# A change to a kernel

A Trainium2 kernel in raw Bass. Each change is traced through the code before it is run; then its result is given, and at the end why.

## The inputs

From the reference program:

~~~python
D_MODEL = 1024
BATCH = 1
SEQ = 256
DEPTH = 2
GRID_W = 64
CTX_LEN = 256
N_MIXERS = 2
N_HEADS = 16
HEAD_DIM = D_MODEL // N_HEADS
NA_KH = 8
NA_KW = 16
NA_QCB = NA_KW
NA_KCB = 2 * NA_KW
WA_KV_HEADS = 4
WA_GROUPS = N_HEADS // WA_KV_HEADS
WA_WINDOW = 128
WA_BLOCK = 128
D_FF = 2816
FFN_RES = 0.5
ROPE_BASE = 10000.0
N_MOD = 9
ALPHA = (2 * DEPTH) ** 0.25
BETA = (8 * DEPTH) ** -0.25
LN_EPS = 1e-5
NEG_INF = -1e30
N_NA_LAYERS = (DEPTH + 1) // 2
N_WA_LAYERS = DEPTH // 2
SGU_HEADS = 4
SGU_HEAD_DIM = 64
SGU_W = SGU_HEADS * SGU_HEAD_DIM
CHUNK = 128
FNET_GROUPS = 4
FNET_GROUP_DIM = 64
FNET_W = FNET_GROUPS * FNET_GROUP_DIM
MLA_HEADS = 4
QK_NOPE_DIM = 128
QK_ROPE_DIM = 64
QK_DIM = QK_NOPE_DIM + QK_ROPE_DIM
V_DIM = 128
Q_LORA = 256
KV_LORA = 128
MLA_W = MLA_HEADS * V_DIM
Q_BLOCK = 128
ROPE_THETA = 10000.0
OFF_U = 0
OFF_V = OFF_U + SGU_W
OFF_F = OFF_V + SGU_W
OFF_Q = OFF_F + FNET_W
OFF_KV = OFF_Q + Q_LORA
OFF_KR = OFF_KV + KV_LORA
N_EXPERTS = 16
EPS = 1e-6
def setup_inputs(seed=0):
    out = dict(first_inputs(seed))
    for name, value in second_inputs(seed + 1).items():
        if name != "x":
            out[name + "_2"] = value
    return out
def setup_inputs(seed=0):
    import zlib
    import numpy as np
    out = dict(_drawn_inputs(seed))
    spreads = {}
    factors = {'ctx': 3.528,
     'b_mod': 7.356,
     'na_rpb': 8.0,
     'wa_sinks': 8.0,
     'ctx_2': 3.392,
     'b_ada_2': 4.233,
     'sgu_norm_2': 8.0,
     'b_sgu_2': 8.0,
     'q_lora_norm_2': 8.0,
     'kv_lora_norm_2': 8.0,
     'q_norm_2': 8.0,
     'k_norm_2': 8.0}
    for name, (base, spread) in spreads.items():
        noise = np.random.default_rng([zlib.crc32(name.encode()), seed]).standard_normal(out[name].shape)
        drawn = base * np.exp(spread * noise) if base else spread * noise
        out[name] = __import__('jax').numpy.asarray(drawn.astype(out[name].dtype))
    for name, factor in factors.items():
        out[name] = (out[name] * factor).astype(out[name].dtype)
    return out
~~~

## The kernel

This version passes the check below. Parts that the changes do not touch are left out, as marked.

~~~python
from contextlib import ExitStack, contextmanager
import numpy as np
import concourse.bass as bass
from concourse import mybir
F32 = mybir.dt.float32
F32R = mybir.dt.float32r
ALU = mybir.AluOpType
ACT = mybir.ActivationFunctionType
AXX = mybir.AxisListType.X
ds = bass.ds
P = 128
D = 1024
KD = D // P
S = 256
C = 256
T = S + C
LAT, CTX = slice(0, S), slice(S, T)
GROUPS = (LAT, CTX)
DEPTH = 2
# ... lines 20 to 22 left out
GRID_W = 64
ROWS = S // GRID_W
HEADS = 16
HD = 64
NA_KH, NA_KW = 8, 16
RPB_PAD = 48
RPB_W = 2 * NA_KW - 1 + 2 * RPB_PAD
# ... lines 30 to 108 left out
class Counts:
    def __init__(self, sems, start=()):
        self.sems, self.n, self.var, self.last = sems, dict(start), {}, None
    def sem(self, key):
        return self.sems[key.split(":")[0]]
    def value(self, key, more=0):
        return self.n.get(key, 0) + self.var.get(key, 0) + more
    def next(self, key, k=1):
        self.n[key] = self.n.get(key, 0) + k
        return self.sem(key), self.value(key)
    def peek(self, key, more=0):
        return self.sem(key), self.value(key, more)
    def filled(self, b):
        return self.sems[f"bank_ready{b}"], self.value(f"bank_read{b}")
    def mark(self, key, k=1):
        self.last = self.next(key, k)
        return self.last[0], k
    @contextmanager
    def loop(self, eng, reps, strides):
# ... lines 128 to 131 left out
        before = dict(self.n)
        with eng.Fori(0, reps) as i:
            self.var = {key: i * k for key, k in strides.items()}
            yield i
            self.settle(eng)
        self.var = {}
        for key, n in self.n.items():
            grown = n - before.get(key, 0)
            assert grown == strides.get(key, 0), (key, grown)
            self.n[key] = before.get(key, 0) + grown * reps
    def settle(self, eng):
        if self.last is not None:
            eng.wait_ge(*self.last)
        self.last = None
SEMS = (
    [f"raw_full{r}" for r in range(RING)]
    + ["hi_ready", "split_ready", "units_done"]
    + [f"bank_ready{b}" for b in range(8)]
# ... lines 150 to 156 stand in the diff
       "slots_ready", "slots_used", "est_hi", "est_ready", "gate_low", "gate_in", "gate_ready", "up_low", "hid_ready", "hidT_hi",
       "y_low", "y_stored", "y_free", "y_loaded"]
)
FIRST_BLOCKS = 6
RIDERS = (12, 18, 12, 12)
def ffn_loops(blocks):
    yield "up", 0, 0, 1, None
    done = 0
    for half, (_, nf) in enumerate(HALVES):
        for kind, first, reps in (("up", 1 - half, nf // 2), ("down", 0, KD // 2)):
            take = min(blocks - done, reps - first)
            if take:
                yield kind, half, first, take, done
                done += take
            if reps - first > take:
                yield kind, half, first + take, reps - first - take, None
N_LOADS = DEPTH + 4 + 2 + 1 + 2 + 1 + 6 + 4
def build(nc, a, out):
# ... lines 175 to 189 left out
    xhi = new("xhi", [P, KD, T], F32R)
    xlo = new("xlo", [P, KD, T], F32R)
# ... lines 192 to 198 left out
    tmp = new("tmp", [P, 4, T])
# ... lines 200 to 202 left out
    eps_ln, eps_rms = small[:, 61:62], small[:, 62:63]
    sinks, nsinks = small[:, 8:24], small[:, 24:40]
    KB = 1024
# ... lines 206 to 222 left out
    px = at("px", [P, 10, T], F32, big)
    vtok = at("vtok", [P, 4, 2 * P], F32, big + 20 * KB)
    fd = at("fd", [P, 4, 4 * P], F32, big + 24 * KB)
    wsT = at("wsT", [P, 4, P], F32, big + 32 * KB)
    qn = at("qn", [P, 4, T], F32, big + 20 * KB)
    qr = at("qr", [P, 2, T], F32, big + 28 * KB)
    kn = at("kn", [P, 4, T], F32, big + 32 * KB)
    kr = at("kr", [P, 2, T], F32, big + 40 * KB)
    vt = at("vt", [P, 4, T], F32, big + 44 * KB)
    sq = at("sq", [P, 6, T], F32, big + 52 * KB)
# ... lines 233 to 254 left out
    def tab(name, *cols):
        at0, w = lay[name]
        return tables[:, at0:at0 + w] if not cols else tables[:, at0 + cols[0]:at0 + cols[1]]
    def v(name, i=0, n=None):
        tile, row, cnt = VEC[name]
        return vec[:, tile, row + i:row + i + (cnt - i if n is None else n)]
# ... lines 261 to 264 left out
    with ExitStack() as ctx:
        s = {name: ctx.enter_context(nc.semaphore(name)) for name in SEMS}
        bank = [ctx.enter_context(nc.psum_tensor(f"bank{b}", [P, T], F32)) for b in range(8)]
        block = ctx.enter_context(nc.Block())
        BANKS = {f"bank_read{b}": 1 for b in range(8)}
        def heads_pair_plan(wa, buf=0):
            items, pvs, outs = [], {}, {}
            group = 0
            for qq in range(2 if wa else 1):
                for e in range(2):
                    rows = slice(e * HD, (e + 1) * HD)
                    for g in range(1 if wa else 2):
                        for tt in range(2):
                            t = 2 * g + tt
                            items.append(dict(
                                nk=4 if g == 0 else 2, key0=0 if g == 0 else S,
                                ops=[(qS[rows, qq, t * P:(t + 1) * P], kS[rows, 0 if g == 0 else S:T])],
                                bias=(None if g else (tab("ident"), tab("wa_mask", tt * S, (tt + 1) * S)) if wa
# ... lines 283 to 301 left out
        def mla_plan(ctx_too):
            items, pvs, outs = [], {}, {}
            group = 0
            for hh in range(MLA_HEADS):
                rows = slice(hh % 2 * HD, hh % 2 * HD + HD)
# ... lines 307 to 326 left out
        def _(sp):
            n = Counts(s)
            unit_no = [0]
            def unit(src, width):
# ... lines 331 to 334 left out
                dst = raw[:, slot, 0:kt * cols].rearrange("p (k c) -> p k c", k=kt)
# ... lines 336 to 343 left out
            def up_down(w_in, w_out, blocks, w, first):
# ... lines 345 to 347 left out
                for kind, half, start, reps, m in ffn_loops(blocks):
                    f0, nf = HALVES[half]
                    with n.loop(sp, reps, dict(split_ready=4 if m is None else 8)) as i:
                        for q in range(4):
                            if m is not None:
                                unit(view[q][:, :, ds(i * 512 + (first + m) * 512, 512)], 1024)
                            if kind == "up":
                                f, part = q // 2, q % 2
                                unit(wi[:, :, ds(i * 256 + ((f0 + 2 * start + f) * P + part * FF), P)], 1024)
                            else:
                                d, part = q // 2, q % 2
# ... lines 359 to 370 left out
            for name in ("c", "c_ctx", "c_2", "c_ctx_2"):
                tile, row, cnt = VEC[name]
                src = a[name] if name in ("c_ctx", "c_ctx_2") else a[name][0]
# ... lines 374 to 438 left out
        def _(pe):
# ... lines 440 to 444 left out
            def acquire(b):
                pe.wait_ge(*n.next(f"bank_read{b}:free"))
            def evacuated(b):
                pe.wait_ge(*n.peek(f"bank_read{b}:free", 1))
# ... lines 449 to 519 left out
            def up_down(cols, blocks):
                before = input_tiles()
                for kind, half, start, reps, m in ffn_loops(blocks):
# ... lines 523 to 528 left out
                    with n.loop(pe, reps, loop):
# ... lines 530 to 534 left out
                        for q in range(4):
# ... lines 536 to 540 left out
                            else:
                                b, part = q // 2, q % 2
# ... lines 543 to 571 left out
            def attend(plan, where=BLOCK1, out_bank=7, started=None, coming=()):
                items, pvs, outs, out_cols = plan
                prob, pT, values, out_hi, out_lo = where
                def score(m):
# ... lines 576 to 586 left out
                    mm.then_inc(s[f"bank_ready{b}"], 1)
# ... lines 588 to 591 left out
                for m, it in enumerate(items):
# ... lines 593 to 600 left out
                    for pv in pvs.get(m, ()):
# ... lines 602 to 605 left out
                        rows, cols = pv["out"]
# ... lines 607 to 609 left out
                        if pv["done"]:
                            mm.then_inc(s[f"bank_ready{out_bank}"], 1)
# ... lines 612 to 621 left out
            mm.then_inc(s["bank_ready4"], 1)
            for k in range(KD):
# ... lines 624 to 627 left out
                mm.then_inc(s[f"bank_ready{b}"], 1)
            pe.wait_ge(*n.next("cond_ready"))
            for l in range(DEPTH):
                ctx_too = l < DEPTH - 1
# ... lines 632 to 652 left out
                else:
                    four = [(0, slice(0, T)), (1, slice(0, T)), (2, LAT), (3, LAT)]
                    def key_head(coming):
# ... lines 656 to 661 left out
                        for j, (b, x) in enumerate(((0, kS[:, LAT]), (2, qS[:, 0, LAT]), (3, qS[:, 1, LAT]))):
# ... lines 663 to 665 left out
                            pe.matmul(bank[rb][:, LAT], tab("rot"), x, start=True, stop=True).then_inc(s[f"bank_ready{rb}"], 1)
                        pe.wait_ge(*n.next("q_ready", 3))
                        pe.wait_ge(*n.peek("bank_read6:free", 1))
# ... lines 669 to 673 left out
                    loop = {"split_ready:use": 4, "bank_read0:free": 1, "bank_read1:free": 1, "bank_read2:free": 1,
                            "bank_read3:free": 1, "bank_read4:free": 4 + 2, "bank_read5:free": 4 + 1, "bank_read6:free": 8 + 1,
                            "bank_read7:free": 2, "p_ready": 8, "q_ready": 3}
# ... lines 677 to 680 left out
                layer_norm(cols)
                up_down(cols, RIDERS[2 * l + 1])
                layer_norm(cols)
            def small_product(b, pairs, o=slice(0, T), rows=slice(0, P), acq=True, ready=True):
                if acq:
                    acquire(b)
                for j, (lhs, rhs) in enumerate(pairs):
                    mm = pe.matmul(bank[b][rows, o], lhs, rhs, start=(j == 0), stop=(j == len(pairs) - 1), skip_group_check=True)
                if ready:
                    mm.then_inc(s[f"bank_ready{b}"], 1)
            def rms_stat(cols):
                acquire(5)
                for k in range(KD):
# ... lines 694 to 699 stand in the diff
                acquire(b)
                for t in range(2):
                    mm = pe.transpose(bank[b][:, t * P:(t + 1) * P], xtok[:, t, k * P:(k + 1) * P], tab("ident"))
                mm.then_inc(s[f"bank_ready{b}"], 1)
            for l in range(DEPTH):
                ctx_too = l < DEPTH - 1
# ... lines 706 to 735 stand in the diff
                    if tt == 0:
                        evacuated(5)
                    for i in range(2):
                        o = bank[b][:, i * S:(i + 1) * S]
# ... lines 740 to 764 stand in the diff
                    for e in range(2):
                        c0 = (2 * i + e) * QK_DIM + QK_NOPE
                        small_product(6 + i, [(wuq[:, k, c0:c0 + QK_ROPE], px[:, 6 + k, cols]) for k in range(2)], cols,
                                      slice(e * HD, (e + 1) * HD), e == 0, e == 1)
                for hh in range(4):
                    small_product(6 + hh % 2, [(wukv[:, hh * S:hh * S + P], px[:, 8, :])])
                for tt in range(4):
                    v_cols = wukv[:, :].rearrange("p (h c) -> p h c", c=S)[:, :, P:S]
                    small_product(6 + tt % 2, [(px[:, 8, tt * P:(tt + 1) * P], v_cols)])
# ... lines 774 to 784 stand in the diff
                attend(mla_plan(ctx_too), BLOCK2)
                for k in range(4):
                    pe.wait_ge(*n.next("x_ready"))
                evacuated(7)
                with n.loop(pe, 2, {"split_ready:use": 4, **{f"bank_read{b}:free": 1 for b in range(4)}}):
                    for b in range(4):
                        acquire(b)
                        product(b, unit(), KD, 0, xhi, xlo, cols, True, True)
                rms_stat(cols)
                pe.wait_ge(*n.next("moe_in_ready", KD))
                small_product(4, [(wr[:, k, :], hm[:, k, cols]) for k in range(KD)], cols, slice(0, N_EXP))
                for tt in tts:
                    for half in range(2):
                        b = 6 + half
                        acquire(b)
                        for j in range(4):
                            mm = pe.transpose(bank[b][:, j * P:(j + 1) * P], hm[:, half * 4 + j, tt * P:(tt + 1) * P], tab("ident"))
                        mm.then_inc(s[f"bank_ready{b}"], 1)
                    if tt == 0:
                        evacuated(4)
# ... lines 805 to 808 left out
                pe.wait_ge(*n.next("softmax_in"))
# ... lines 810 to 812 left out
                mm.then_inc(s["bank_ready4"], 1)
# ... lines 814 to 824 left out
                for g in range(len(tts) // 2):
                    for c2 in range(2):
# ... lines 827 to 832 left out
                        mm.then_inc(s[f"bank_ready{b}"], 1)
# ... lines 834 to 842 left out
                def turn():
# ... lines 844 to 848 left out
                    mm.then_inc(s["bank_ready4"], 1)
# ... lines 850 to 871 left out
                pe.wait_ge(*n.next("y_loaded", 16 * 2 * len(tts)))
                for k in range(KD):
# ... lines 874 to 879 left out
                    mm.then_inc(s[f"bank_ready{b}"], 1)
            pe.wait_ge(*n.next("h_ready", 7))
            for t in range(2):
                for half in range(2):
# ... lines 884 to 888 left out
                    mm.then_inc(s[f"bank_ready{b}"], 1)
        @block.scalar
        def _(act):
# ... lines 892 to 894 left out
            def own():
                if n.last is not None:
                    act.wait_ge(*n.last)
            def passed():
                act.sem_inc(s["act_passed"], 1)
            def split():
# ... lines 901 to 907 left out
                act.activation(whi[:, slot, :], raw[:, slot, :], ACT.Copy).then_inc(*n.mark("hi_ready"))
# ... lines 909 to 915 left out
            def condition(name):
                tile, row, cnt = VEC[name]
                src = vec[:, tile, row:row + 2 * KD].rearrange("p (g k) -> p k g", g=2)
                own()
                act.activation(cs[:, :, :], src, ACT.Silu).then_inc(*n.mark("cs_ready"))
# ... lines 921 to 965 left out
            def layer_norm(cols):
# ... lines 967 to 970 left out
                act.wait_ge(*n.filled(5))
                act.activation(tmp[:, 0, cols], bank[5][:, cols], ACT.Sqrt, bias=eps_ln).then_inc(*n.mark("bank_read5"))
# ... lines 973 to 979 left out
            def attend(plan, out_tile, where=BLOCK1, out_bank=7, after=lambda m: None):
                items, pvs, outs, out_cols = plan
                prob, pT, values, out_hi, out_lo = where
                def exp(m):
# ... lines 984 to 990 left out
                    if it["sink"]:
                        own()
                        passed()
                        act.activation(small[:, 4 + m % 2:5 + m % 2], sinks[:, ds(it["qhead"] + out_tile(0) * 2, 1)], ACT.Exp,
                                       bias=small[:, m % 2:m % 2 + 1]).then_inc(*n.mark("sink_exp"))
                exp(0)
                exp(1)
                for m, it in enumerate(items):
                    act.wait_ge(*n.filled(6))
                    src = bank[6][:, 0:it["nk"] * P].rearrange("p (k q) -> p k q", q=P)
                    act.activation(pT[:, it["pg"], 0:it["nk"], it["tt"] * P:(it["tt"] + 1) * P], src, ACT.Copy)\
                        .then_inc(*n.mark("bank_read6"))
# ... lines 1003 to 1005 left out
                    for qq in outs.get(m, ()):
                        act.wait_ge(*n.filled(out_bank))
# ... lines 1008 to 1024 left out
            for l in range(DEPTH):
                ctx_too = l < DEPTH - 1
# ... lines 1027 to 1036 left out
                if l == 0:
                    units(3)
                    for pair in range(KD):
                        more = pair < KD - 1
                        act.activation(qS[:, 0, :], bank[0][:, :], ACT.Copy, scale=HD ** -0.5).then_inc(*n.mark("bank_read0"))
                        n.next("bank_read1")
                        act.activation(vF[:, :], bank[2][:, :], ACT.Copy).then_inc(*n.mark("bank_read2"))
# ... lines 1044 to 1047 left out
                else:
                    def key_head(i, k):
                        act.activation(kS[:, :], bank[0][:, :], ACT.Copy).then_inc(*n.mark("bank_read0"))
                        act.activation(vF[:, :], bank[1][:, :], ACT.Copy).then_inc(*n.mark("bank_read1"))
# ... lines 1052 to 1072 left out
            def rms_stat(cols):
                act.wait_ge(*n.next("h_ready"))
                for k in range(KD):
                    act.activation(hm[:, k, cols], h[:, k, cols], ACT.Square).then_inc(*n.mark("squared"))
                act.wait_ge(*n.filled(5))
                act.activation(tmp[:, 0, cols], bank[5][:, cols], ACT.Sqrt, bias=eps_rms).then_inc(*n.mark("bank_read5"))
            def square(j, x, c):
                act.activation(sq[:, j, c], x, ACT.Square).then_inc(*n.mark("squared"))
            def root(b, j, c):
                act.wait_ge(*n.filled(b))
                act.activation(tmp[:, j, c], bank[b][:, c], ACT.Sqrt, bias=eps_rms).then_inc(*n.mark(f"bank_read{b}"))
            def copy(b, dst, src):
                act.wait_ge(*n.filled(b))
                act.activation(dst, src, ACT.Copy).then_inc(*n.mark(f"bank_read{b}"))
            n.next("h_ready", 7)
            for b in (4, 5):
                n.next(f"bank_read{b}", 4)
            for l in range(DEPTH):
                ctx_too = l < DEPTH - 1
                cols = slice(0, T) if ctx_too else LAT
                tts = range(4 if ctx_too else 2)
                rms_stat(slice(0, T))
                input_of(hm, None, lambda k, g: mcol(2 + l, 0, k, g), slice(0, T))
                for j in range(10):
                    units(1)
                    c = cols if j < 8 else slice(0, T)
                    act.activation(px[:, j, c], bank[j % 4][:, c], ACT.Gelu_apprx_tanh if j < 4 else ACT.Copy)\
                        .then_inc(*n.mark(f"bank_read{j % 4}"))
                own()
# ... lines 1102 to 1121 stand in the diff
                    copy(6 + i, qr[:, i, cols], bank[6 + i][:, cols])
                for b in (6, 7):
                    n.next(f"bank_read{b}", 4)
                own()
                for hh in range(4):
# ... lines 1127 to 1143 stand in the diff
                        units(1)
                        n.next(f"bank_read{b}")
                rms_stat(cols)
                input_of(hm, None, lambda k, g: mcol(2 + l, 3, k, g), cols, False)
                n.next("bank_read4")
                for tt in tts:
                    for b in (6, 7):
                        copy(b, htok[:, tt, (b - 6) * 512:(b - 5) * 512], bank[b][:, :])
                    if tt == 0:
                        n.next("bank_read5")
                act.wait_ge(*n.next("logits_moved"))
                nt = len(tts)
                act.activation(aff[:, 0:nt, :], aff[:, 0:nt, :], ACT.Exp).then_inc(*n.mark("softmax_exp"))
                for b in (4, 5):
                    n.next(f"bank_read{b}")
                for g in range(nt // 2):
                    for k in range(KD):
                        b = 4 + k % 4
                        if k % 2:
                            copy(b, xsT[:, k, :, g * CAP:(g + 1) * CAP], bank[b][:, :].rearrange("p (e s) -> p e s", s=CAP))
# ... lines 1164 to 1168 left out
                def tokens(e):
                    passed()
                    act.activation(est[:, :, 0:64].unsqueeze(2), xsT[:, :, ds(e, 1), :], ACT.Copy).then_inc(*n.mark("est_hi"))
                def hidden_high():
                    act.wait_ge(*n.filled(4))
# ... lines 1174 to 1176 left out
                def gate(turned):
                    units(4)
                    act.activation(tmp[0:64, 0, :], bank[0][64:P, :], ACT.Copy).then_inc(*n.mark("gate_low"))
                    n.next("bank_read0")
                    act.wait_ge(*n.next("gate_in"))
                    act.activation(tmp[0:64, 1, :], tmp[0:64, 1, :], ACT.Silu).then_inc(*n.mark("gate_ready"))
                    if turned:
                        hidden_high()
                def up():
                    units(4)
                    act.activation(tmp[0:64, 2, :], bank[1][64:P, :], ACT.Copy).then_inc(*n.mark("up_low"))
                    n.next("bank_read1")
                def down():
                    units(4)
                    act.wait_ge(*n.next("y_free"))
                    for half in range(2):
                        act.activation(ysb[0:64, half * 512:(half + 1) * 512], bank[2 + half][64:P, :], ACT.Copy).then_inc(*n.mark("y_low"))
# ... lines 1194 to 1219 left out
        def _(dve):
# ... lines 1221 to 1223 left out
            dve.sem_inc(s["split_ready"], RING)
            def own():
                if n.last is not None:
                    dve.wait_ge(*n.last)
# ... lines 1228 to 1248 left out
            def mod_columns(b, m, j):
                dve.wait_ge(*n.filled(b))
# ... lines 1251 to 1260 left out
            def finish_mods(m, first, blocks, bias, plus_one=(), halved=()):
# ... lines 1262 to 1264 left out
                dve.tensor_tensor(x, x, b.unsqueeze(2).broadcast_to([P, 4 * blocks, 2]), ALU.add).then_inc(*n.mark("dve"))
# ... lines 1266 to 1270 left out
            def low(k):
                dve.wait_ge(*n.next("xhi_ready"))
                dve.tensor_tensor(xlo[:, k, :], hm[:, k, :], xhi[:, k, :].bitcast(F32), ALU.subtract).then_inc(*n.mark("x_ready"))
# ... lines 1274 to 1332 left out
                            dve.tensor_tensor(lo, x, hi.bitcast(F32), ALU.subtract).then_inc(*n.mark("hidden_ready"))
# ... lines 1334 to 1336 left out
                dve.sem_inc(*n.mark("h_ready"))
            def layer_norm(cols, l, j, then=None, finish=None):
# ... lines 1339 to 1341 left out
                dve.tensor_copy(tmp[:, 1, cols], bank[4][:, cols]).then_inc(*n.mark("bank_read4"))
# ... lines 1343 to 1348 left out
                if then:
                    m, shift, scale = then
                    bias = v("ln_b", i, KD).unsqueeze(2).broadcast_to([P, KD, 2])
# ... lines 1352 to 1383 left out
            def attend(plan, out_tile, where=BLOCK1, out_bank=7, started=None, after=lambda m: None):
# ... lines 1385 to 1397 left out
                def normalise(m):
# ... lines 1399 to 1406 left out
                    dve.reciprocal(total, total).then_inc(*n.mark("dve"))
                    own()
                    x = prob[:, m % 2, 0:it["nk"] * P]
                    dve.tensor_scalar(x, x, total, None, ALU.mult).then_inc(*n.mark("p_ready"))
# ... lines 1411 to 1426 left out
            def rotate(b, x):
                dve.wait_ge(*n.filled(b))
                own()
                dve.tensor_tensor(tmp[:, 1, LAT], bank[b][:, LAT], tab("sin"), ALU.mult).then_inc(*n.mark(f"bank_read{b}"))
                own()
                dve.tensor_tensor(x, x, tab("cos"), ALU.mult).then_inc(*n.mark("dve"))
                own()
                dve.tensor_tensor(x, x, tmp[:, 1, LAT], ALU.add).then_inc(*n.mark("q_ready"))
            def out_projection(cols, m):
# ... lines 1436 to 1444 left out
                dve.sem_inc(*n.mark("h_ready"))
            dve.memset(cond[:, :, :].bitcast(F32), 0.0).then_inc(*n.mark("dve"))
            dve.memset(eps_ln, LN_EPS).then_inc(*n.mark("dve"))
            dve.memset(eps_rms, RMS_EPS).then_inc(*n.mark("dve"))
            dve.wait_ge(*n.filled(4))
            own()
            dve.tensor_copy(vec[:, :, :], bank[4][:, :].rearrange("p (j c) -> p j c", c=P)).then_inc(*n.mark("bank_read4"))
            own()
            dve.tensor_scalar(nsinks[:, :], sinks[:, :], -1.0, None, ALU.mult).then_inc(*n.mark("vec_ready"))
            for k in range(KD):
                b = 5 + k % 2
                dve.wait_ge(*n.filled(b))
# ... lines 1457 to 1462 left out
            for l in range(DEPTH):
                ctx_too = l < DEPTH - 1
# ... lines 1465 to 1476 left out
                if l == 0:
                    units(3)
                    for pair in range(KD):
# ... lines 1480 to 1483 left out
                        def values():
                            dve.wait_ge(*n.filled(6))
                            dve.tensor_copy(vS[:, :, :], bank[6][:, :].rearrange("p (t c) -> p t c", c=P)).then_inc(*n.mark("bank_read6"))
# ... lines 1487 to 1489 left out
                else:
                    def key_head(i, k):
                        for b in range(4):
                            n.next(f"bank_read{b}")
                        dve.wait_ge(*n.filled(6))
                        own()
                        dve.tensor_copy(vS[:, :, 0:HD], bank[6][:, :].rearrange("p (t c) -> p t c", c=P)[:, :, 0:HD])\
                            .then_inc(*n.mark("bank_read6"))
# ... lines 1498 to 1518 left out
            def rms_modulate(m, scale, cols, split_too):
                own()
                dve.sem_inc(*n.mark("h_ready"))
                groups = [(g, c) for g, c in enumerate(GROUPS) if c.start < cols.stop]
                dve.wait_ge(*n.next("bank_read5"))
                own()
                dve.reciprocal(tmp[:, 1, cols], tmp[:, 0, cols]).then_inc(*n.mark("dve"))
                own()
                def scaled(k):
                    for g, c in groups:
                        dve.scalar_tensor_tensor(hm[:, k, c], h[:, k, c], mcol(m, scale, k, g), tmp[:, 1, c], ALU.mult, ALU.mult)\
                            .then_inc(*n.mark("scaled" if (g, c) == groups[-1] else "dve"))
                if split_too:
                    scaled_and_low(scaled)
                else:
                    for k in range(KD):
                        scaled(k)
            def copy(b, dst, src, key=None):
                dve.wait_ge(*n.filled(b))
                own()
                dve.tensor_copy(dst, src).then_inc(*n.mark(key or f"bank_read{b}"))
# ... lines 1540 to 1546 stand in the diff
            for name in ("qn", "qr"):
                own()
                dve.tensor_scalar(v(name), v(name), QK_DIM ** -0.5, None, ALU.mult).then_inc(*n.mark("dve"))
            own()
            dve.sem_inc(*n.mark("h_ready"))
            for k in range(KD):
                b = 4 + k % 2
                copy(b, h[:, k, CTX], bank[b][:, 0:S])
            for l in range(DEPTH):
                ctx_too = l < DEPTH - 1
                cols = slice(0, T) if ctx_too else LAT
                tts = range(4 if ctx_too else 2)
                nt = len(tts)
                rms_modulate(2 + l, 1, slice(0, T), True)
# ... lines 1561 to 1577 stand in the diff
                    for i in range(2):
# ... lines 1579 to 1619 stand in the diff
                more = 1 if ctx_too else 0
                with n.loop(dve, 2, strides(dve=4 * more, **{f"bank_read{b}": 1 for b in range(4)})) as i:
                    for b in range(4):
                        units(1)
                        residual(b, 2 + l, 2, i * 4 + b, cols)
                rms_modulate(2 + l, 4, cols, False)
                copy(4, tmp[0:N_EXP, 0, cols], bank[4][0:N_EXP, cols])
                copy(5, aff[:, 0:nt, :], bank[5][:, 0:nt * N_EXP].rearrange("p (t e) -> p t e", e=N_EXP))
                for b in (6, 7):
                    n.next(f"bank_read{b}", nt)
                A = aff[:, 0:nt, :]
                peak, total = pos[:, 0, 0:nt], pos[:, 1, 0:nt]
                own()
                dve.tensor_reduce(peak, A, AXX, ALU.max).then_inc(*n.mark("dve"))
                own()
                dve.tensor_tensor(A, A, peak.unsqueeze(2).broadcast_to([P, nt, N_EXP]), ALU.subtract).then_inc(*n.mark("logits_moved"))
                dve.wait_ge(*n.next("softmax_exp"))
                dve.tensor_reduce(total, A, AXX, ALU.add).then_inc(*n.mark("dve"))
                own()
                dve.reciprocal(total, total).then_inc(*n.mark("dve"))
                own()
                dve.tensor_tensor(A, A, total.unsqueeze(2).broadcast_to([P, nt, N_EXP]), ALU.mult).then_inc(*n.mark("softmax_in"))
                copy(4, tmp[0:N_EXP, 1, cols], bank[4][0:N_EXP, cols])
                for g in range(nt // 2):
# ... lines 1644 to 1656 left out
                    dve.tensor_tensor(place, place, taken, ALU.mult).then_inc(*n.mark("dve"))
# ... lines 1658 to 1660 left out
                for tt in tts:
                    own()
                    dve.tensor_tensor(oh[:, tt, :, :], pos[:, tt, :].unsqueeze(2).broadcast_to([P, N_EXP, CAP]),
                                      tab("slots").unsqueeze(1).broadcast_to([P, N_EXP, CAP]), ALU.is_equal).then_inc(*n.mark("dve"))
# ... lines 1665 to 1681 left out
                dve.sem_inc(*n.mark("slots_used"))
# ... lines 1683 to 1686 left out
                def hidden_low():
                    dve.wait_ge(*n.next("hidT_hi"))
                    dve.tensor_tensor(hidT[:, :, 64:P], bank[4][:, 0:256].rearrange("p (j c) -> p j c", c=64),
                                      hidT[:, :, 0:64].bitcast(F32), ALU.subtract).then_inc(*n.mark("bank_read4"))
                def gate(turned):
# ... lines 1692 to 1694 left out
                    dve.tensor_tensor(tmp[0:64, 1, :], bank[0][0:64, :], tmp[0:64, 0, :], ALU.add).then_inc(*n.mark("bank_read0"))
                    own()
                    dve.sem_inc(*n.mark("gate_in"))
                    if turned:
                        hidden_low()
                def up():
                    units(4)
                    dve.wait_ge(*n.next("up_low"))
                    dve.tensor_tensor(tmp[0:64, 2, :], bank[1][0:64, :], tmp[0:64, 2, :], ALU.add).then_inc(*n.mark("bank_read1"))
                    dve.wait_ge(*n.next("gate_ready"))
                    own()
                    dve.tensor_tensor(hid[0:64, :], tmp[0:64, 1, :], tmp[0:64, 2, :], ALU.mult).then_inc(*n.mark("hid_ready"))
                def down():
# ... lines 1708 to 1713 left out
                    dve.sem_inc(*n.mark("slots_used"))
# ... lines 1715 to 1732 left out
                for k in range(KD):
                    b = 4 + k % 4
                    dve.wait_ge(*n.filled(b))
                    residual(b, 2 + l, 5, k, cols)
                own()
                dve.sem_inc(*n.mark("h_ready"))
            for t in range(2):
                for half in range(2):
                    b = 4 + half
                    dve.wait_ge(*n.filled(b))
# ... lines 1743 to 1745 left out
            dve.sem_inc(*n.mark("out_ready"))
        @block.gpsimd
        def _(pool):
# ... lines 1749 to 1751 left out
            pool.wait_ge(*n.next("x_ready", 2 * KD))
            n.next("bank_read7", RIDERS[0])
            rpb = a["rpb"]
            with n.loop(pool, 2, dict(bank_read7=4, bias_loaded=8 * 64, bias_ready=8)) as i:
                for f in range(4):
                    pool.wait_ge(*n.peek("bank_read7", -1))
                    for e in range(2):
                        for t in range(2):
                            for r2 in range(2):
# ... lines 1761 to 1763 left out
                                rows = rpb[ds(head, 1), row0:row0 + ROWS, 0:GRID_W]
                                src = bass.AP(rpb.tensor, rows.offset, [[1, GRID_W], [RPB_W, ROWS], [1, GRID_W]])
# ... lines 1766 to 1816 left out
~~~

## The check

Each version is built for the chip and then run in the instruction-level simulator with its race detector on. The run must end, and the outputs must be finite and agree with the reference within bounds. A version can fail by a data race, a semaphore race, a deadlock, NaN or inf, wrong values, a read of memory that it has not written, or a refusal by the build. The simulator fills memory that was never written with NaN and refuses most reads of bytes that still belong to an earlier tile.

## Change 1, to the kernel above

~~~diff
--- before.py
+++ after.py
@@ -150,7 +150,7 @@
     + [f"bank_read{b}" for b in range(8)]
     + ["act", "dve", "pe_passed", "act_passed",
        "zeroed", "inputs_loaded", "vec_ready", "cs_ready", "cond_ready", "mod_ready",
-       "out_ready", "hm_ready", "scaled", "xhi_ready", "x_ready", "hidden_ready", "h_ready",
+       "out_ready", "hm_ready", "scaled", "inverse_ready", "xhi_ready", "x_ready", "hidden_ready", "h_ready",
        "centered", "squared", "max_ready", "p_ready", "ao_hi", "stored",
        "bias_loaded", "bias_ready", "sink_ready", "sink_exp",
        "small_loaded", "ctx_loaded", "moe_in_ready", "norm_ready", "q_ready", "ya_ready", "logits_moved", "softmax_in", "softmax_exp",
@@ -694,6 +694,8 @@
                     pe.wait_ge(*n.next("squared"))
                     mm = pe.matmul(bank[5][:, cols], tab("mean_d"), hm[:, k, cols], start=(k == 0), stop=(k == KD - 1))
                 mm.then_inc(s["bank_ready5"], 1)
+            def row_of(part):
+                return tab("ident")[:, 32 * part:32 * part + 1].broadcast_to([P, P])
             pe.wait_ge(*n.next("ctx_loaded", 16))
             for k in range(KD):
                 b = 4 + k % 2
@@ -706,30 +708,53 @@
                 cols = slice(0, T) if ctx_too else LAT
                 tts = range(4 if ctx_too else 2)
                 rms_stat(slice(0, T))
+                def fourier(i):
+                    b = 4 + i
+                    for g in range(len(tts) // 2):
+                        for part in range(2):
+                            for t in range(2):
+                                mm = pe.matmul(bank[b][:, g * S:(g + 1) * S], fd[:, 2 * g + t, i * S + part * P:i * S + (part + 1) * P],
+                                               tab("dft_n", (2 * part + t) * S, (2 * part + t + 1) * S),
+                                               start=(part + t == 0), stop=(part + t == 2), skip_group_check=True)
+                    mm.then_inc(s[f"bank_ready{b}"], 1)
                 first_products(range(3), cols, input_tiles())
                 for j in range(3, 10):
                     acquire(j % 4)
                     product(j % 4, unit(), KD, 0, xhi, xlo, cols if j < 8 else slice(0, T), True, True)
                 pe.wait_ge(*n.next("small_loaded", 5 * 16))
-                for b, tiles, m in ((4, 2, "mean_256"), (5, 2, "mean_256"), (6, 1, "mean_128")):
-                    c = slice(0, T) if b == 6 else cols
-                    acquire(b)
+                acquire(4)
+                for part, (tiles, m) in enumerate(((2, "mean_256"), (2, "mean_256"), (1, "mean_128"))):
+                    c = slice(0, T) if part == 2 else cols
                     for j in range(tiles):
                         pe.wait_ge(*n.next("squared"))
-                        mm = pe.matmul(bank[b][:, c], tab(m), sq[:, 2 * (b - 4) + j, c], start=(j == 0), stop=(j == tiles - 1))
-                    mm.then_inc(s[f"bank_ready{b}"], 1)
+                        mm = pe.matmul(bank[4][32 * part:32 * part + 32, c], tab(m)[:, 0:32], sq[:, 2 * part + j, c],
+                                       start=(j == 0), stop=(j == tiles - 1), skip_group_check=True)
+                mm.then_inc(s["bank_ready4"], 1)
                 acquire(7)
                 for hh in range(4):
                     mm = pe.transpose(bank[7][:, hh * P:(hh + 1) * P], wsgu[:, hh, :], tab("ident"))
                 mm.then_inc(s["bank_ready7"], 1)
-                pe.wait_ge(*n.next("norm_ready", 5))
+                for tt in tts:
+                    b = 6 + tt % 2
+                    acquire(b)
+                    for i in range(2):
+                        mm = pe.matmul(bank[b][:, i * S:(i + 1) * S], px[:, 4 + i, tt * P:(tt + 1) * P], tab("dft_d"),
+                                       start=True, stop=True, skip_group_check=True)
+                    mm.then_inc(s[f"bank_ready{b}"], 1)
+                pe.wait_ge(*n.next("inverse_ready"))
+                for part in range(3):
+                    small_product(5 + part, [(row_of(part)[0:96, :], tmp[0:96, 0, slice(0, T) if part == 2 else cols])],
+                                  slice(0, T) if part == 2 else cols)
+                evacuated(6)
+                evacuated(7)
+                acquire(4)
+                fourier(0)
                 for tt in tts:
                     b = 4 + tt % 2
                     acquire(b)
                     for i in range(2):
                         mm = pe.transpose(bank[b][:, i * P:(i + 1) * P], px[:, 2 + i, tt * P:(tt + 1) * P], tab("ident"))
                     mm.then_inc(s[f"bank_ready{b}"], 1)
-                evacuated(7)
                 for tt in tts:
                     b = 4 + tt % 2
                     acquire(b)
@@ -740,25 +765,8 @@
                         pe.matmul(o, vtok[:, tt, i * P:(i + 1) * P], wsT[:, 2 * i:2 * i + 2, :], start=True, stop=False, skip_group_check=True)
                         mm = pe.matmul(o, tab("ones")[0:1, :], bsgu[0:1, i * S:(i + 1) * S], start=False, stop=True, skip_group_check=True)
                     mm.then_inc(s[f"bank_ready{b}"], 1)
-                for tt in tts:
-                    b = 6 + tt % 2
-                    acquire(b)
-                    for i in range(2):
-                        mm = pe.matmul(bank[b][:, i * S:(i + 1) * S], px[:, 4 + i, tt * P:(tt + 1) * P], tab("dft_d"),
-                                       start=True, stop=True, skip_group_check=True)
-                    mm.then_inc(s[f"bank_ready{b}"], 1)
-                evacuated(6)
-                evacuated(7)
-                for i in range(2):
-                    b = 4 + i
-                    acquire(b)
-                    for g in range(len(tts) // 2):
-                        for part in range(2):
-                            for t in range(2):
-                                mm = pe.matmul(bank[b][:, g * S:(g + 1) * S], fd[:, 2 * g + t, i * S + part * P:i * S + (part + 1) * P],
-                                               tab("dft_n", (2 * part + t) * S, (2 * part + t + 1) * S),
-                                               start=(part + t == 0), stop=(part + t == 2), skip_group_check=True)
-                    mm.then_inc(s[f"bank_ready{b}"], 1)
+                acquire(5)
+                fourier(1)
                 for hh in range(4):
                     small_product(6 + hh % 2, [(wuq[:, k, hh * QK_DIM:hh * QK_DIM + P], px[:, 6 + k, cols]) for k in range(2)], cols)
                 for i in range(2):
@@ -774,11 +782,19 @@
                 for side in range(2):
                     c = slice(0, T) if side else cols
                     pe.wait_ge(*n.next("squared", 5 if side else 6))
+                    acquire(4 + side)
                     for hh in range(4):
                         r = sq[:, 4, c] if side else sq[:, 4 + hh // 2, c]
                         m = "half0" if side else f"half{hh % 2}"
-                        small_product(4 + hh, [(tab("mean_192"), sq[:, hh, c]), (tab(m), r)], c)
-                pe.wait_ge(*n.next("norm_ready", 8 + 8))
+                        small_product(4 + side, [(tab("mean_192")[:, 0:32], sq[:, hh, c]), (tab(m)[:, 0:32], r)], c,
+                                      slice(32 * hh, 32 * hh + 32), False, hh == 3)
+                for side in range(2):
+                    c = slice(0, T) if side else cols
+                    pe.wait_ge(*n.next("inverse_ready"))
+                    for hh in range(4):
+                        small_product(4 + hh, [(row_of(hh), tmp[:, side, c])], c)
+                for j in range(4):
+                    evacuated(4 + j)
                 for j, x in enumerate((qr[:, 0, LAT], qr[:, 1, LAT], kr[:, 0, LAT], kr[:, 1, LAT])):
                     small_product(4 + j, [(tab("rot"), x)], LAT)
                 pe.wait_ge(*n.next("q_ready", 4))
@@ -1102,20 +1118,28 @@
                 for j, t in enumerate((2, 3, 6, 7, 8)):
                     c = cols if t < 8 else slice(0, T)
                     square(j, px[:, t, c], c)
-                for j in range(3):
-                    root(4 + j, j, slice(0, T) if j == 2 else cols)
+                act.wait_ge(*n.filled(4))
+                if ctx_too:
+                    act.activation(tmp[0:96, 0, :], bank[4][0:96, :], ACT.Sqrt, bias=eps_rms[0:96, :]).then_inc(*n.mark("bank_read4"))
+                else:
+                    act.activation(tmp[64:96, 0, CTX], bank[4][64:96, CTX], ACT.Sqrt, bias=eps_rms[64:96, :]).then_inc(*n.mark("act"))
+                    act.activation(tmp[0:96, 0, LAT], bank[4][0:96, LAT], ACT.Sqrt, bias=eps_rms[0:96, :]).then_inc(*n.mark("bank_read4"))
                 n.next("bank_read7")
                 for tt in tts:
+                    copy(6 + tt % 2, fd[:, tt, :], bank[6 + tt % 2][:, :])
+                for b in (5, 6, 7):
+                    n.next(f"bank_read{b}")
+                act.wait_ge(*n.filled(4))
+                act.activation(xhi[:, 2, cols], bank[4][:, cols], ACT.Copy).then_inc(*n.mark("xhi_ready"))
+                n.next("bank_read4")
+                for tt in tts:
                     n.next(f"bank_read{4 + tt % 2}", 2)
-                for tt in tts:
-                    copy(6 + tt % 2, fd[:, tt, :], bank[6 + tt % 2][:, :])
+                act.wait_ge(*n.filled(5))
+                act.activation(xhi[:, 3, cols], bank[5][:, cols], ACT.Copy).then_inc(*n.mark("xhi_ready"))
+                n.next("bank_read5")
                 act.wait_ge(*n.next("ya_ready"))
                 for i in range(2):
                     act.activation(xhi[:, i, cols], px[:, i, cols], ACT.Copy).then_inc(*n.mark("xhi_ready"))
-                for i in range(2):
-                    act.wait_ge(*n.filled(4 + i))
-                    act.activation(xhi[:, 2 + i, cols], bank[4 + i][:, cols], ACT.Copy).then_inc(*n.mark("xhi_ready"))
-                    n.next(f"bank_read{4 + i}")
                 for hh in range(4):
                     copy(6 + hh % 2, qn[:, hh, cols], bank[6 + hh % 2][:, cols])
                 for i in range(2):
@@ -1127,17 +1151,15 @@
                     square(hh, qn[:, hh, cols], cols)
                 for i in range(2):
                     square(4 + i, qr[:, i, cols], cols)
-                for hh in range(4):
-                    root(4 + hh, hh, cols)
-                act.wait_ge(*n.next("norm_ready", 5 + 8))
+                root(4, 0, cols)
+                for b in (6, 7):
+                    act.wait_ge(*n.peek(f"bank_read{b}"))
                 for hh in range(4):
                     square(hh, kn[:, hh, :], slice(0, T))
                 square(4, px[:, 9, :], slice(0, T))
-                for hh in range(4):
-                    root(4 + hh, hh, slice(0, T))
-                n.next("norm_ready", 8)
+                root(5, 1, slice(0, T))
                 for b in range(4, 8):
-                    n.next(f"bank_read{b}")
+                    n.next(f"bank_read{b}", 3)
                 attend(mla_plan(ctx_too), lambda hh: 4 + hh, BLOCK2)
                 with n.loop(act, 2, strides(**{f"bank_read{b}": 1 for b in range(4)})):
                     for b in range(4):
@@ -1540,7 +1562,7 @@
             def inverse(b, j, c):
                 dve.wait_ge(*n.next(f"bank_read{b}"))
                 own()
-                dve.reciprocal(tmp[:, j, c], tmp[:, j, c]).then_inc(*n.mark("dve"))
+                dve.reciprocal(tmp[:, j, c], tmp[:, j, c]).then_inc(*n.mark("inverse_ready"))
             def normed(dst, src, weight, root, key="norm_ready"):
                 own()
                 dve.scalar_tensor_tensor(dst, src, weight, root, ALU.mult, ALU.mult).then_inc(*n.mark(key))
@@ -1561,17 +1583,35 @@
                 for j in range(10):
                     units(1)
                     n.next(f"bank_read{j % 4}")
-                for j in range(3):
-                    inverse(4 + j, j, slice(0, T) if j == 2 else cols)
+                copy(7, wsT[:, :, :], bank[7][:, :].rearrange("p (h c) -> p h c", c=P))
+                dve.wait_ge(*n.next("bank_read4"))
+                own()
+                if ctx_too:
+                    dve.reciprocal(tmp[0:96, 0, :], tmp[0:96, 0, :]).then_inc(*n.mark("inverse_ready"))
+                else:
+                    dve.reciprocal(tmp[64:96, 0, CTX], tmp[64:96, 0, CTX]).then_inc(*n.mark("dve"))
+                    dve.reciprocal(tmp[0:96, 0, LAT], tmp[0:96, 0, LAT]).then_inc(*n.mark("inverse_ready"))
+                for tt in tts:
+                    n.next(f"bank_read{6 + tt % 2}")
+                dve.wait_ge(*n.filled(5))
+                own()
                 for i in range(2):
-                    normed(px[:, 2 + i, cols], px[:, 2 + i, cols], v("sgu", 2 * l + i, 1), tmp[:, 0, cols])
-                for i in range(2):
-                    normed(px[:, 6 + i, cols], px[:, 6 + i, cols], v("qlora", 2 * l + i, 1), tmp[:, 1, cols])
-                normed(px[:, 8, :], px[:, 8, :], v("kvlora", l, 1), tmp[:, 2, :])
-                copy(7, wsT[:, :, :], bank[7][:, :].rearrange("p (h c) -> p h c", c=P))
+                    x = px[:, 2 + i, cols]
+                    dve.scalar_tensor_tensor(x, x, v("sgu", 2 * l + i, 1), bank[5][:, cols], ALU.mult, ALU.mult)\
+                        .then_inc(*n.mark("bank_read5" if i else "dve"))
+                dve.wait_ge(*n.next("xhi_ready"))
+                dve.tensor_tensor(xlo[:, 2, cols], bank[4][:, cols], xhi[:, 2, cols].bitcast(F32), ALU.subtract).then_inc(*n.mark("bank_read4"))
                 for tt in tts:
                     b = 4 + tt % 2
                     copy(b, vtok[:, tt, :], bank[b][:, 0:2 * P])
+                dve.wait_ge(*n.filled(6))
+                for i in range(2):
+                    x = px[:, 6 + i, cols]
+                    dve.scalar_tensor_tensor(x, x, v("qlora", 2 * l + i, 1), bank[6][:, cols], ALU.mult, ALU.mult)\
+                        .then_inc(*n.mark("bank_read6" if i else "dve"))
+                dve.wait_ge(*n.filled(7))
+                dve.scalar_tensor_tensor(px[:, 8, :], px[:, 8, :], v("kvlora", l, 1), bank[7][:, :], ALU.mult, ALU.mult)\
+                    .then_inc(*n.mark("bank_read7"))
                 for tt in tts:
                     b = 4 + tt % 2
                     dve.wait_ge(*n.filled(b))
@@ -1579,41 +1619,42 @@
                         for e in range(2):
                             rows = slice(e * HD, (e + 1) * HD)
                             x = px[rows, i, tt * P:(tt + 1) * P]
-                            own()
                             dve.tensor_tensor(x, x, bank[b][rows, i * S + e * P:i * S + (e + 1) * P], ALU.mult)\
                                 .then_inc(*n.mark(f"bank_read{b}" if i + e == 2 else "dve"))
                 own()
                 dve.sem_inc(*n.mark("ya_ready"))
-                for tt in tts:
-                    n.next(f"bank_read{6 + tt % 2}")
+                dve.wait_ge(*n.next("xhi_ready"))
+                dve.tensor_tensor(xlo[:, 3, cols], bank[5][:, cols], xhi[:, 3, cols].bitcast(F32), ALU.subtract).then_inc(*n.mark("bank_read5"))
+                own()
+                dve.sem_inc(*n.mark("x_ready", 2))
                 for i in range(2):
                     dve.wait_ge(*n.next("xhi_ready"))
                     dve.tensor_tensor(xlo[:, i, cols], px[:, i, cols], xhi[:, i, cols].bitcast(F32), ALU.subtract).then_inc(*n.mark("x_ready"))
-                for i in range(2):
-                    dve.wait_ge(*n.next("xhi_ready"))
-                    dve.tensor_tensor(xlo[:, 2 + i, cols], bank[4 + i][:, cols], xhi[:, 2 + i, cols].bitcast(F32), ALU.subtract)\
-                        .then_inc(*n.mark(f"bank_read{4 + i}"))
-                    own()
-                    dve.sem_inc(*n.mark("x_ready"))
                 n.next("bank_read6", 3)
                 n.next("bank_read7", 3)
                 for hh in range(4):
                     copy(6 + hh % 2, kn[:, hh, :], bank[6 + hh % 2][:, :])
                 for tt in range(4):
                     copy(6 + tt % 2, vt[:, tt, :], bank[6 + tt % 2][:, :])
-                for hh in range(4):
-                    inverse(4 + hh, hh, cols)
+                inverse(4, 0, cols)
+                inverse(5, 1, slice(0, T))
+                own()
                 for hh in range(4):
                     rows = slice(hh % 2 * HD, hh % 2 * HD + HD)
-                    normed(qn[:, hh, cols], qn[:, hh, cols], v("qn", l, 1), tmp[:, hh, cols])
+                    b = bank[4 + hh]
+                    dve.wait_ge(*n.filled(4 + hh))
+                    x = qn[:, hh, cols]
+                    dve.scalar_tensor_tensor(x, x, v("qn", l, 1), b[:, cols], ALU.mult, ALU.mult).then_inc(*n.mark("dve"))
                     x = qr[rows, hh // 2, cols]
-                    normed(x, x, v("qr", l, 1)[rows, :], tmp[rows, hh, cols])
-                for hh in range(4):
-                    inverse(4 + hh, hh, slice(0, T))
+                    dve.scalar_tensor_tensor(x, x, v("qr", l, 1)[rows, :], b[rows, cols], ALU.mult, ALU.mult).then_inc(*n.mark(f"bank_read{4 + hh}"))
                 for hh in range(4):
                     rows = slice(hh % 2 * HD, hh % 2 * HD + HD)
-                    normed(kn[:, hh, :], kn[:, hh, :], v("kn", l, 1), tmp[:, hh, :])
-                    normed(kr[rows, hh // 2, :], px[rows, 9, :], v("kr", l, 1)[rows, :], tmp[rows, hh, :])
+                    b = bank[4 + hh]
+                    dve.wait_ge(*n.filled(4 + hh))
+                    x = kn[:, hh, :]
+                    dve.scalar_tensor_tensor(x, x, v("kn", l, 1), b[:, :], ALU.mult, ALU.mult).then_inc(*n.mark("dve"))
+                    dve.scalar_tensor_tensor(kr[rows, hh // 2, :], px[rows, 9, :], v("kr", l, 1)[rows, :], b[rows, :], ALU.mult, ALU.mult)\
+                        .then_inc(*n.mark(f"bank_read{4 + hh}"))
                 for j, x in enumerate((qr[:, 0, LAT], qr[:, 1, LAT], kr[:, 0, LAT], kr[:, 1, LAT])):
                     rotate(4 + j, x)
                 attend(mla_plan(ctx_too), lambda hh: 4 + hh, BLOCK2)
~~~

### Trace

1. The hunks in order.
- SEMS: adds `inverse_ready`.
- PE: `row_of(part)`, column `32*part` of `ident` broadcast to [P, P].
- PE mixer: `fourier(i)` factored out. The three means are packed into bank 4, partitions 0:32, 32:64, 64:96. The `dft_d` matmuls move earlier. Selector matmuls spread `tmp[0:96, 0]` into banks 5, 6, 7. `fourier(0)` runs before the vtok transposes. The `norm_ready, 5` wait and one `evacuated(7)` go.
- PE: `fourier(1)` stays after the SGU loop.
- PE MLA: q and k means packed into banks 4, 5. Eight selector matmuls into banks 4 to 7. `norm_ready, 16` is replaced by four `evacuated`.
- ACT: one Sqrt over bank 4 in layer 0 (two in layer 1), `fd` copies earlier, `xhi` 2 and 3 before 0 and 1, `root(4, 0)`, `root(5, 1)`, peeks on `bank_read6/7`.
- DVE: `inverse` marks `inverse_ready`, norms read PSUM and are reordered, an inner `own()` goes, `x_ready, 2`.

2. Meaning of the counters. `filled(b)` waits for `bank_ready{b}` to reach the local `bank_read{b}` count. The initial `start` values are left out; the code implies an offset of one fill, so `acquire(b)` needs all earlier fills read and `evacuated(b)` needs the latest fill read.

3. Do fills and reads match, layer 0 (nt=4)?
- Bank 4 fills: stats, `fourier(0)`, vtok tt 0 and 2, SGU tt 0 and 2, q means, two selectors, rot: 10. ACT: mark 1, next 1, next 2+2, `root` 1, next 3: 10. DVE: next, xlo mark, 2 copies, 2 SGU marks, `inverse`, 2 marks, `rotate`: 10.
- Bank 5: selector, vtok 2, SGU 2, `fourier(1)`, k means, 2 selectors, rot: 10. ACT: 1+4+1+1+3 = 10. DVE: 1+2+2+1+1+2+1 = 10.
- Bank 6: dft 2, selector 1, q 3, kn 2, vt 2, selectors 2, rot 1: 13. ACT 2+1+3+4+3, DVE 2+1+3+4+2+1, both 13.
- Bank 7 has the same plus the wsT fill, counted on both engines.
With nt=2 the dft fills drop to one per bank 6, 7 and the vtok and SGU fills to one per bank 4, 5, alike on all engines. `inverse_ready` gets 3 increments and 3 waits per layer; `x_ready` gets 2+1+1 against four waits.

4. Deadlock? `evacuated(6)` and `evacuated(7)` now follow the selector fills, so they wait for DVE's qlora and kvlora norms, which mark `bank_read6` and `bank_read7`. The DVE order before those:
- `dve.wait_ge(*n.filled(5))`, sgu norms: selector 0 is filled, passes.
- `dve.wait_ge(*n.next("xhi_ready"))` before `xlo[:, 2]`.
- vtok copies with `filled(4)`, `filled(5)`.
- only then `filled(6)` and the qlora norm.
That `xhi_ready` comes from ACT's `xhi[:, 2, cols]` copy, behind `act.wait_ge(*n.filled(4))`, which needs the `fourier(0)` fill. PE issues `fourier(0)` after `evacuated(6)`. If `evacuated(6)` waits for the selector's read, the cycle is PE → DVE qlora norm → DVE xlo wait → ACT copy → PE `fourier(0)`.

5. Is that reading of `evacuated` right? `acquire`: `next(":free")` raises the count, then waits for `bank_read >= count`. `evacuated`: `peek(":free", 1)` waits for count+1 without raising it. This is the value the next `acquire` would wait for, whatever the offset. The next `acquire(6)` must wait until the latest fill is read, or it would overwrite it. The passing code agrees: `small_product(4, ...)` then `evacuated(4)` guards the use of `tmp[0:N_EXP, 0]` copied from that very fill.

6. Numbers, layer 0, bank 6. Let F be PE's `bank_read6:free` count before the dft loop. `acquire(6)` at tt=0 gives F+1, at tt=2 F+2. `small_product(6, ...)` with the default `acq=True` gives F+3. `evacuated(6)` waits for `bank_read6 >= F+4`. The semaphore stands at F+1 when tt=0 acquires. ACT's `copy(6, fd[:, 0])` makes F+2, `copy(6, fd[:, 2])` makes F+3. F+4 comes only from `n.mark("bank_read6" if i else "dve")` in the qlora norm. No other increment of `bank_read6` can occur: ACT's next is the `qn` copy, behind `ya_ready`.

7. Can DVE get past the `xhi_ready` wait on an older increment? The `input_of` increments of `xhi_ready` are consumed by `low(k)` waits via `n.next`, so the count is level; the old code used the same `next` for a fresh ACT copy. The parts of `scaled_and_low` are left out. Even so, the first vtok `copy(4, ...)` waits on `filled(4)` for a transpose fill that PE issues after `evacuated(6)`, so DVE still blocks ahead of the qlora norm. The cycle holds on two separate lines.

8. Can ACT break it? After the `fd` copies its `filled(4)` counts the stats read plus one fill, which is `fourier(0)`. `bank_ready4` has only the stats increment. ACT stops there. PE, DVE and ACT are all stopped in layer 0 of block two, on every schedule.

9. Anything met earlier?
- Stats: each part starts with `start=(j == 0)` in its own quadrant. The Trainium skill, "PSUM — Partial Sum Buffer", states that groups in different quadrants of one bank are independent. Output start partitions 0, 32, 64 with 32 columns of `tab(m)` match the column-tile rule. In layer 0 all 512 columns of 0:96 are written, so the Sqrt reads written bytes.
- Sqrt writes `tmp[0:96, 0]`; the prior reader, the `rms_modulate` reciprocal, precedes `scaled`, which ACT's input path consumed before the `px` products.
- The DVE wsT copy now comes first: `filled(7)` needs only the squares and `small_loaded`; dft tt=1 `acquire(7)` waits on its mark. Closed.
- `fd` at `big + 24 KB` is apart from `px` (0 to 20 KB) and `sq` (52 KB on). Its earlier write against the previous block's use of that space rests on lines left out.
- dft reads `px[:, 4:6]`: the `squared` wait covers a square issued after `own()` on the last `px` copy, and ACT's queue is strict FIFO.
- Selector: waits `inverse_ready`, operands both on partitions 0:96, float32. The stationary operand `row_of` has step 0 along the free dimension; the Trainium skill does not say whether that is refused for a float32 matmul. This stays an open chance of refusal at build.
- `scalar_tensor_tensor` with one PSUM input and an SBUF pointer scalar starting with its SBUF tensor is legal, including the `rows` slices.

10. Later places, briefly. The vtok transposes read `px[:, 2:4]` after the sgu norms; only `evacuated(6)` orders tt=0, through DVE's in-order later mark. The `wuq` products follow `acquire(6)`, after the qlora mark. In layer 1 the selector for part 2 reads `tmp[0:64, 0, CTX]`, holding earlier finite values, times zero. None of these is reached.

11. Weighing. The wait cycle of steps 4 to 8 follows from printed lines and is certain on every schedule. A refusal of the zero-step stationary operand would come earlier but has no support in the lines. No race is found before the stall. The forecast is a deadlock at `evacuated(6)` in the first layer of block two.

Verdict before the run: it deadlocks (chance of passing: 3 in 100).

### Result

The version deadlocked.

~~~text
DeadlockException: Deadlock detected!
simulate(): machine quiescent with 18 timeline(s) still parked — deadlock:
  core 0 I-12308: parked on SemWait { wait: SyncWait { sync_type: semaphore, id: 111, ant_name: Some("bank_ready4"), wait_mode: sem_ge_imm, wait_value: Some(75), wait_reg: None }, receive_overhead_ns: 8 }
  core 0 I-17589: parked on SemWait { wait: SyncWait { sync_type: semaphore, id: 137, ant_name: Some("xhi_ready"), wait_mode: sem_ge_imm, wait_value: Some(57), wait_reg: None }, receive_overhead_ns: 7 }
[cut]
~~~

## Trying a fix

Steps 4 to 8 found it: ACT's `filled(4)` is the `bank_ready4` wait for 75, DVE's `xlo[:, 2]` wait is `xhi_ready` at 57; PE's line is cut. Both `evacuated` calls must precede the selector fills, so that they count only the `fd` and `wsT` copies.

~~~diff
--- before.py
+++ after.py
@@ -742,10 +742,10 @@
                                        start=True, stop=True, skip_group_check=True)
                     mm.then_inc(s[f"bank_ready{b}"], 1)
+                evacuated(6)
+                evacuated(7)
                 pe.wait_ge(*n.next("inverse_ready"))
                 for part in range(3):
                     small_product(5 + part, [(row_of(part)[0:96, :], tmp[0:96, 0, slice(0, T) if part == 2 else cols])],
                                   slice(0, T) if part == 2 else cols)
-                evacuated(6)
-                evacuated(7)
                 acquire(4)
                 fourier(0)
~~~

The waits now need only ACT's `fd` copies, which nothing later on PE holds back, so `fourier(0)` is issued. No count changes. The first vtok transpose still follows the sgu norms, since `acquire(4)` needs the `xlo[:, 2]` mark; the `wuq` and `wukv` products follow the qlora and kvlora marks. The remaining risk lies in what the stall hid: reuse of `big` in left-out lines, and values from the packed statistics. Chance of passing: 85 in 100.

The patched version passed the check.

The run confirms that the wait cycle is gone and that nothing it hid fails the check; the patched version was not run on a chip. The patch cures the fault. The pair now asks for the same counts as the selectors' own `acquire(6)` and `acquire(7)`, so it is redundant for those banks. It gives up some overlap: the bank 5 selector also waits for the `fd` copies, and the bank 6 selector for the last of them, out of bank 7.

## Why change 1 failed

The rule comes from the two helpers: `acquire(b)` raises the `:free` count and `evacuated(b)` waits for that count plus one, so it always means the read of the latest fill issued. Before the change the latest fills of banks 6 and 7 were the `dft_d` ones, read by ACT's `fd` copies, and nothing those copies wait for was issued after the pair.

A chip would hang too (not run): no schedule meets the waits, and the Trainium skill, "Debugging Trainium Hangs", lists unsatisfiable semaphore waits as a cause of hangs.

The trace in hindsight. The forecast was right. Steps 4 to 6 decided it: `evacuated(6)` needs F+4, which only the qlora norm gives. The totals of step 3 (10, 10, 13) recount correctly.

Step 10 is false in "only `evacuated(6)` orders tt=0": the `acquire(4)` of that transpose waits for the `bank_read4` mark of the `xlo[:, 2, cols]` subtract, which DVE issues after the sgu norms. In the patched version `evacuated(6)` stands ahead of the selectors, where it no longer waits for any DVE norm, and the check reports no race.

The doubt in step 9 over the zero-step `row_of` operand is settled for the build, which accepted it; on a chip, not run. Step 2 inferred the starting counts, and steps 7 and 9 rested partly on left-out lines (`scaled_and_low`, earlier use of the `fd` space).

To carry over. When a wait meaning "the latest fill of this bank has been read" moves, or a new fill of the same bank lands ahead of it, work out which reader it now waits for. Then check whether that reader stands behind work the waiting engine has not yet issued.
